# A change to a kernel

A Trainium2 kernel in raw Bass. Each change is traced through the code before it is run; then its result is given, and at the end why.

## The inputs

From the reference program:

~~~python
D_MODEL = 2048
BATCH = 1
SEQ = 256
DEPTH = 1
MIX_WIDTH = D_MODEL
ATT_WIDTH = MIX_WIDTH // 2
HGRN_WIDTH = MIX_WIDTH - ATT_WIDTH
HEAD_DIM = 128
N_ATT_HEADS = ATT_WIDTH // HEAD_DIM
N_KV_GROUPS = 2
HEADS_PER_GROUP = N_ATT_HEADS // N_KV_GROUPS
KV_WIDTH = N_KV_GROUPS * HEAD_DIM
CMP_BLOCK = 32
CMP_STRIDE = 16
SEL_BLOCK = 64
N_SEL = 16
WINDOW = 512
Q_BLOCK = 64
FORCE_BONUS = 1.0e4
ROPE_THETA = 10000.0
HGRN_HEAD_DIM = 128
N_HGRN_HEADS = HGRN_WIDTH // HGRN_HEAD_DIM
HGRN_CHUNK = 64
N_EXPERT_GROUPS = 4
EXPERTS_PER_GROUP = 8
N_EXPERTS = N_EXPERT_GROUPS * EXPERTS_PER_GROUP
EXPERT_TOP_K = 2
D_EXPERT = 512
IN_COLS = ATT_WIDTH + 6 * KV_WIDTH + 3 * N_ATT_HEADS + 4 * HGRN_WIDTH
EPS = 1e-6
kernel_name = 'hybrid_nsa_hgrn2_hmoe_block'
_drawn_inputs = setup_inputs
def setup_inputs(seed: int = 0) -> dict:
    key = jax.random.key(seed)
    ks = jax.random.split(key, 32)
    f32 = jnp.float32
    def nrm(k, shape, scale):
        return jax.random.normal(k, shape, f32) * scale
    L, D = DEPTH, D_MODEL
    offset = jax.random.randint(ks[2], (BATCH, 1), 0, 1024, dtype=jnp.int32)
    return {
        'x': nrm(ks[0], (BATCH, SEQ, D), 1.0),
        'c': nrm(ks[1], (BATCH, D), 1.0),
        'positions': offset + jnp.arange(SEQ, dtype=jnp.int32)[None, :],
        'w_ada': nrm(ks[3], (L, D, 6 * D), 0.5 * D ** -0.5),
        'b_ada': nrm(ks[4], (L, 6 * D), 0.02),
        'g_pre_mix': 1.0 + nrm(ks[5], (L, D), 0.05),
        'g_post_mix': 1.0 + nrm(ks[6], (L, D), 0.05),
        'g_pre_ffn': 1.0 + nrm(ks[7], (L, D), 0.05),
        'g_post_ffn': 1.0 + nrm(ks[8], (L, D), 0.05),
        'w_in': nrm(ks[9], (L, D, IN_COLS), D ** -0.5),
        'w_out': nrm(ks[10], (L, MIX_WIDTH, D), MIX_WIDTH ** -0.5),
        'cmp_pe_k': nrm(ks[11], (L, CMP_BLOCK, HEAD_DIM), 0.02),
        'cmp_w1_k': nrm(ks[12], (L, CMP_BLOCK * HEAD_DIM, HEAD_DIM), (CMP_BLOCK * HEAD_DIM) ** -0.5),
        'cmp_w2_k': nrm(ks[13], (L, HEAD_DIM, HEAD_DIM), HEAD_DIM ** -0.5),
        'cmp_pe_v': nrm(ks[14], (L, CMP_BLOCK, HEAD_DIM), 0.02),
        'cmp_w1_v': nrm(ks[15], (L, CMP_BLOCK * HEAD_DIM, HEAD_DIM), (CMP_BLOCK * HEAD_DIM) ** -0.5),
        'cmp_w2_v': nrm(ks[16], (L, HEAD_DIM, HEAD_DIM), HEAD_DIM ** -0.5),
        'hgrn_lb_logits': nrm(ks[17], (L + 1, HGRN_WIDTH), 0.5),
        'hgrn_g_norm': 1.0 + nrm(ks[18], (L, HGRN_WIDTH), 0.05),
        'w_group': nrm(ks[19], (L, D, N_EXPERT_GROUPS), D ** -0.5),
        'b_group': nrm(ks[20], (L, N_EXPERT_GROUPS), 0.01),
        'w_router': nrm(ks[21], (L, D, N_EXPERTS), D ** -0.5),
        'b_router': nrm(ks[22], (L, N_EXPERTS), 0.01),
        'w_gate': nrm(ks[23], (L, N_EXPERT_GROUPS, EXPERTS_PER_GROUP, D, D_EXPERT), D ** -0.5),
        'w_up': nrm(ks[24], (L, N_EXPERT_GROUPS, EXPERTS_PER_GROUP, D, D_EXPERT), D ** -0.5),
        'w_down': nrm(ks[25], (L, N_EXPERT_GROUPS, EXPERTS_PER_GROUP, D_EXPERT, D), D_EXPERT ** -0.5),
    }
def setup_inputs(seed=0):
    import zlib
    import numpy as np
    out = dict(_drawn_inputs(seed))
    spreads = {}
    factors = {'g_post_ffn': 3.885,
     'cmp_pe_k': 64.0,
     'cmp_pe_v': 8.0,
     'b_group': 3.158,
     'b_router': 6.414}
    for name, (base, spread) in spreads.items():
        noise = np.random.default_rng([zlib.crc32(name.encode()), seed]).standard_normal(out[name].shape)
        drawn = base * np.exp(spread * noise) if base else spread * noise
        out[name] = jnp.asarray(drawn.astype(out[name].dtype))
    for name, factor in factors.items():
        out[name] = (out[name] * factor).astype(out[name].dtype)
    return out
~~~

## The kernel

This version passes the check below. Parts that the changes do not touch are left out, as marked.

~~~python
from contextlib import ExitStack
import numpy as np
import concourse.bass as bass
from concourse import mybir
ALU = mybir.AluOpType
ACT = mybir.ActivationFunctionType
AX = mybir.AxisListType.X
F32 = mybir.dt.float32
I32 = mybir.dt.int32
U32 = mybir.dt.uint32
P = 128
D = 2048
S = 256
TT = S // P
KT = D // P
# ... lines 16 to 20 left out
BLK = 512
NC_CMP = 15
CMP_LEN, CMP_STRIDE = 32, 16
NGRP, EPG = 4, 8
NE = NGRP * EPG
FE = 512
CAP = 64
# ... lines 28 to 32 left out
HB = 6
ADA_BLOCKS = 6 * D // BLK
# ... lines 35 to 59 left out
HEAD_TILES = 15
TURNS = (8, 14, 20)
CHUNKS = [(0, 4), (4, 4), (8, 4), (12, 2), (14, 2)]
BY_DVE = [k0 + i for k0, n in CHUNKS for i in range(n // 2)]
BY_ACT = [k0 + i for k0, n in CHUNKS for i in range(n // 2, n)]
HEAD_COL = COL_HQ + 128
C_ID, C_NEG, C_UP, C_LEV, C_CNEG, C_C01, C_IOTA, C_SUM, C_INVF = 0, 128, 256, 384, 576, 608, 640, 704, 864
# ... lines 67 to 74 stand in the diff
    t = np.zeros((P, C_COLS), np.float32)
    r = np.arange(P)
    t[:, C_ID:C_ID + P] = np.eye(P)
    t[:, C_NEG:C_NEG + P] = np.where(r[None, :] > r[:, None], NEG, 0.0)
    t[:, C_UP:C_UP + P] = r[:, None] < r[None, :]
    j, i = (r % 32)[:, None], np.arange(32)[None, :]
    for n, s in enumerate([16, 8, 4, 2, 1]):
# ... lines 82 to 113 left out
        self.sem = sem
        self.n = 0
class Lane:
# ... lines 117 to 119 left out
        self.last = None
    def do(self, ins, sig=None):
        sig = sig or self.own
        ins.then_inc(sig.sem, 1)
        sig.n = sig.n + 1
        self.last = (sig, sig.n)
    def settle(self):
        sig, n = self.last
        self.eng.wait_ge(sig.sem, n)
def block_kernel(nc, a, out):
    late_sums = nc.dram_tensor("late_sums", [4 * KT, P], F32, kind="Internal").ap()
    late_rows = nc.dram_tensor("late_rows", [4 * KT, P], F32, kind="Internal").ap()
    with ExitStack() as ctx:
# ... lines 133 to 135 left out
        def sig(name):
            if name in STAGE_OF:
                stages, n = STAGE_OF[name]
                counted = sig(stages)
                assert counted.n == n - 1, name
                return counted
            if name not in sems:
                sems[name] = Signal(ctx.enter_context(nc.semaphore(name)))
            return sems[name]
        def wait(eng, name, n=1):
            if name in STAGE_OF:
                name, n = STAGE_OF[name]
            eng.wait_ge(sig(name).sem, n)
        def inc(ins, name):
            counted = sig(name)
            ins.then_inc(counted.sem, 1)
            counted.n = counted.n + 1
        ring = sb("ring", [P, HB, 8, BLK])
# ... lines 154 to 156 left out
        body = sb("body", [P, 5120 + D + 2 * BLK + D])
        RN, RG1, wide, RG0 = body[:, 0:5120], body[:, 5120:7168], body[:, 7168:8192], body[:, 8192:10240]
        cst = sb("cst", [P, C_COLS])
        vec = sb("vec", [P, 2, P])
        vrow = RN[:, 0:256].rearrange("p (a b) -> p a b", a=2)
        head_sums = [wide[:, :], RN[:, 3584:4608]]
# ... lines 163 to 171 left out
        cwo = sb("cwo", [P, TT, NE])
        wk = sb("wk", [P, TT, 2])
        flag = sb("flag", [P, 1], I32)
# ... lines 175 to 178 left out
        wrt = RN[:, 0:576].rearrange("p (k c) -> p k c", k=KT)
        silc = RN[:, 2560:3072].rearrange("p (k c) -> p k c", k=KT)
        wg24 = RN[:, 3072:3584].rearrange("p (k c) -> p k c", k=KT)
# ... lines 182 to 188 left out
        vtok = RN[:, 0:1024].rearrange("p (b t c) -> p b t c", b=2, t=TT)
# ... lines 190 to 199 left out
        htok = RN[:, 1024:5120].rearrange("p (i t c) -> p i t c", i=4, t=TT)
        kT = RG0[:, :].rearrange("p (h t) -> p h t", h=NH)
        slot4, z = (ring[:, s, :, :].rearrange("p a b -> p (a b)") for s in (4, 5))
# ... lines 203 to 212 left out
        y_square, x2_square = RN[:, 3328:3328 + BLK], RN[:, 0:D]
        router_s = RN[:, 1024:1600].rearrange("p (k c) -> p k c", k=KT)
        router_a = RN[:, 2304:3328].rearrange("p (k c) -> p k c", k=KT)
        halves_T = RN[:, 3840:3968]
        bias_sum, bias40, bias_diag = RN[:, 3968:4004], RN[:, 4008:4048], RN[0:36, 4052:4088]
        x2T = RT[:, 0:KT, :]
        h2T = x2T
        ysum = RT[:, KT:2 * KT, :].rearrange("p a b -> p (a b)").rearrange("p (t d) -> p t d", t=TT)
        tokT = RN[:, 0:2048].rearrange("p (k s) -> p k s", k=KT)
        onehot = RN[:, 2048:2304].rearrange("p (t s) -> p t s", t=TT)
        hid = RN[:, 2304:2816]
# ... lines 224 to 229 stand in the diff
        cw = cst[:, C_NEG:C_NEG + 2 * NE].rearrange("p (t e) -> p t e", t=TT)
        sel_rstd = cst[:, C_NEG + 2 * NE:C_NEG + 4 * NE].rearrange("p (t e) -> p t e", t=TT)
        rstd2 = st[:, 40:42]
        blocks_of = lambda w: w.rearrange("p (k c) -> p k c", c=BLK)
        ODD = [blocks_of(RT[:, 0:KT, :].rearrange("p a b -> p (a b)")), blocks_of(RH[:, :]), blocks_of(body[:, 4096:8192])]
        AHEAD = blocks_of(RT[:, KT:2 * KT, :].rearrange("p a b -> p (a b)"))
        dhid, dsil, dhidT = hid, sil, RN[:, 0:512]
        GB = [4, 5, 6]
# ... lines 238 to 240 left out
        bank = [ctx.enter_context(nc.psum_tensor(f"bank{i}", [P, BLK], F32)) for i in range(8)]
        def last_bank(i):
            return bank[LAST_BANKS[i % 4]][:, :]
# ... lines 244 to 251 left out
        def free(ins, name):
            ins.then_inc(sig(f"freed{PLACE[name][0]}").sem, 1)
# ... lines 254 to 259 left out
        def flat(name):
            s = PLACE[name][0]
            if s >= HB:
                return RT[:, 16 * (s - HB):16 * (s - HB) + 16, :].rearrange("p a b -> p (a b)")
            return ring[:, s, :, :].rearrange("p a b -> p (a b)")
# ... lines 265 to 267 left out
        def _(sp):
            def send(name, src):
                s, n = PLACE[name]
                if n:
                    sp.wait_ge(sig(f"freed{s}").sem, n)
                sp.dma_start(rows_of(name, src.shape[1], src.shape[2]), src).then_inc(sig(f"landed{s}").sem, 16)
# ... lines 274 to 278 left out
            def head(c, r):
                s, n = PLACE[("head", c, r)]
                k0, w = CHUNKS[c][0], CHUNKS[c][1] * P
                if n:
                    sp.wait_ge(sig(f"freed{s}").sem, n)
                dst = rows_of(("head", c, r), 4, 2 * w)
                for rows, landing in [(range(0, 2), f"landed{s}"), (range(2, 4), f"rest_landed{r}")]:
                    j0, j1 = rows[0], rows[-1] + 1
                    for m in range(2):
                        sp.dma_start(dst[:, j0:j1, m * w:(m + 1) * w],
                                     ada_k[:, 4 * r + j0:4 * r + j1, m * D + k0 * P:m * D + k0 * P + w]).then_inc(sig(landing).sem, 16)
# ... lines 290 to 295 left out
            def late(n):
                w, r = n // 4, n % 4
                send(("ada", n), ada_k[:, 4 * r:4 * r + 4, 2 * D + 1024 * w:2 * D + 1024 * (w + 1)])
# ... lines 299 to 301 left out
            sp.wait_ge(sig("small_loads_sent").sem, 1)
# ... lines 303 to 335 left out
            sp.wait_ge(sig("products").sem, 8)
# ... lines 337 to 347 left out
            wait(sp, "pc_ready")
# ... lines 349 to 374 left out
            def expert_halves(e):
                g, u, d = (w[bass.ds(e, 1)].rearrange("o p x -> p (o x)") for w in (wg, wu, wd))
                return [w[:, c:c + 4096] for w in (g, u, d) for c in (0, 4096)]
            def dst_of(s):
                return ring[:, s, :, :].rearrange("p a b -> p (a b)")
            def first_piece(s):
                wait(sp, f"freed{s}", len(SLOT_LOADS[s]))
                sp.dma_start(dst_of(s), expert_halves(0)[s]).then_inc(sig(f"expert_landed{s}").sem, 16)
            for s in (1, 0, 2):
                first_piece(s)
            wait(sp, "rows_sent", 16 * 8)
            wait(sp, "x_permuted1")
            odd = [w.rearrange("p k c -> p (k c)") for w in ODD]
            sp.dma_start(AHEAD.rearrange("p k c -> p (k c)"), expert_halves(1)[3]).then_inc(sig("ahead_landed").sem, 16)
            first_piece(4)
            wait(sp, "gate2_out", 16)
            sp.dma_start(odd[2], expert_halves(1)[2]).then_inc(sig("odd_landed2").sem, 16)
            for s in (3, 5):
                first_piece(s)
            used(sp, ("out", 3, 1))
            sp.wait_ge(sig("x2_ready").sem, 8)
            sp.dma_start(odd[1], expert_halves(1)[1]).then_inc(sig("odd_landed1").sem, 16)
            wait(sp, "logit_halves1")
            sp.dma_start(odd[0], expert_halves(1)[0]).then_inc(sig("odd_landed0").sem, 16)
            def first_pieces(e, q, which=range(3)):
                pieces = expert_halves(e + 2)
                for s in which:
                    sp.wait_ge(sig("expert_used").sem, e * HB + (s + 1))
                    dst, name = (odd[s], f"odd_landed{s}") if q else (dst_of(s), f"expert_landed{s}")
                    sp.dma_start(dst, pieces[s]).then_inc(sig(name).sem, 16)
            def last_pieces(e, used_of, pieces=range(3, HB)):
                for s in pieces:
                    sp.wait_ge(sig("expert_used").sem, used_of * HB + (s + 1))
                    sp.dma_start(dst_of(s), expert_halves(e)[s]).then_inc(sig(f"expert_landed{s}").sem, 16)
            first_pieces(0, 0)
            last_pieces(2, 0, (3,))
# ... lines 411 to 423 stand in the diff
            over = nc.sync.value_load(flag[0:1, 0:1], min_val=0, max_val=2 * S)
            wait(sp, "expert_used", NE * HB)
            with sp.If(over > 0):
                with sp.Fori(0, NE) as e:
                    sp.wait_ge(sig("dense_used").sem, e + 1)
                    for s, src in enumerate(expert_halves(e)):
                        sp.dma_start(dst_of(s), src).then_inc(sig(f"dense_landed{s}").sem, 16)
                    for s in range(HB):
                        sp.wait_ge(sig(f"dense_landed{s}").sem, e * 16 + 16)
                    sp.sem_inc(sig("dense_here").sem, 1)
            with sp.Else():
                sp.nop()
            for name, n, tt, c0, c1 in (("out_ready", 1, 0, 1536, D), ("first_out", 1, 0, 0, 512), ("first_out", 3, 0, 512, 1536),
                                        ("out_ready", 2, 1, 0, 1024), ("out_ready", 3, 1, 1024, 1536), ("out_ready", 4, 1, 1536, D)):
                sp.wait_ge(sig(name).sem, n)
                sp.dma_start(out[tt * P:(tt + 1) * P, c0:c1], x_t[:, tt, c0:c1]).then_inc(sig("stored").sem, 16)
            sp.wait_ge(sig("stored").sem, 96)
        @block.tensor
        def _(pe):
# ... lines 443 to 456 left out
            def first_mod(rs):
                for r in rs:
# ... lines 459 to 462 left out
                    for js, m in [(range(4), 0), (range(4), 1)] if r < 3 else [(range(2), 0), (range(2), 1), (range(2, 4), 0), (range(2, 4), 1)]:
                        if js[0] == 2:
                            wait(pe, "rest_landed3", 32)
                        for j in js:
                            last = mm(bank[5 + m][32 * j:32 * j + 32, :], silc[:, 4 * r + j, :], w[:, j, m * BLK:(m + 1) * BLK],
                                      start=r == 0, stop=r == 3, skip_group_check=True)
                    free(last, ("head", 0, r))
            def constant_products(n, first_chunk=False):
                for _ in range(n):
                    mm(bank[0 if first_chunk else 7][:, S + 64:2 * S], ident, cst[:, C_UP:C_UP + 192], start=first_chunk, stop=True,
                       skip_group_check=True)
            def head_columns(c):
# ... lines 475 to 481 left out
                for j in range(2 * n):
                    last = mm(bank[7][:, S + 2 * k0 + j:S + 2 * k0 + j + 1], head_sums[c % 2][:, j * P:(j + 1) * P], ones[:, 0:1], start=c == 0, stop=True,
                              skip_group_check=True)
                last.then_inc(sig("column_sums").sem, 1)
            def late_row(w, out):
                pe.wait_ge(sig("part_ready").sem, 5 + w + 1)
                for j in range(4):
                    last = mm(out[32 * j:32 * j + 32, :], ones[:, 0:32], late_sum[w][:, j * S:(j + 1) * S], start=True, stop=True,
                              skip_group_check=True)
# ... lines 491 to 502 left out
            for c in range(5):
                k0, nk = CHUNKS[c]
                for k in range(k0, k0 + nk):
# ... lines 506 to 516 left out
                    for n, t in enumerate(tiles):
# ... lines 518 to 520 left out
                        last = mm(half_, w[:, k % 2, t * P:(t + 1) * P], hT[:, k, :],
                                  start=k == 0 and (t == 0 or t % 2 == 1), stop=k == KT - 1, skip_group_check=True)
# ... lines 523 to 528 left out
            for r in range(4):
                for j in range(4):
                    k = 4 * r + j
                    last = mm(bank[4][32 * j:32 * j + 32, 0:S], wg24[:, k, :], hT[:, k, :], start=r == 0, stop=r == 3,
                              skip_group_check=True)
# ... lines 534 to 544 left out
            def feature_steps(name, ks):
                for k in ks:
# ... lines 547 to 549 left out
                    for m in range(4):
                        last = mm(bank[PAIR[name][m // 2]][:, (m % 2) * S:(m % 2 + 1) * S], w[:, m * P:(m + 1) * P], hT[:, k, :],
                                  start=k == 0 and m % 2 == 0, stop=k == KT - 1, skip_group_check=True)
                    if k % 8 == 7:
                        free(last, (name, k // 8))
            def key_value_steps(name, ks):
                b, b2 = PAIR[name]
                for k in ks:
# ... lines 558 to 560 left out
                    for m in range(2):
                        mm(bank[b][:, m * S:(m + 1) * S], w[:, m * P:(m + 1) * P], hT[:, k, :],
                           start=k == 0 and m == 0, stop=k == KT - 1, skip_group_check=True)
                    for tt in range(TT):
                        last = mm(bank[b2][:, tt * S:(tt + 1) * S], hT[:, k, tt * P:(tt + 1) * P], w[:, 2 * P:4 * P],
                                  start=k == 0 and tt == 0, stop=k == KT - 1, skip_group_check=True)
                    if k % 8 == 7:
                        free(last, (name, k // 8))
            def token_steps(name, ks):
                for k in ks:
# ... lines 571 to 585 left out
            def level(n):
# ... lines 587 to 601 left out
                elif s == 64:
                    for tt in range(TT):
                        for h in range(NH):
                            t0 = tt * P
                            last = mm(bank[5][64 * tt:64 * tt + 64, h * 64:(h + 1) * 64], zh[:, h, t0:t0 + 64], zh[:, h, t0 + 64:t0 + P],
                                      start=True, stop=True, skip_group_check=True)
                elif s == 32:
                    for h in range(NH):
                        for tt in range(TT):
                            for q in range(2):
                                t0 = tt * P + q * 64
                                last = mm(bank[3][64 * q:64 * q + 32, (tt * NH + h) * 32:(tt * NH + h + 1) * 32],
                                          zh[:, h, t0:t0 + 32], zh[:, h, t0 + 32:t0 + 64], start=True, stop=True,
                                          skip_group_check=True)
                else:
                    for h in range(NH):
                        for tt in range(TT):
                            for q in range(4):
# ... lines 620 to 622 left out
                                last = mm(bank[4 + n % 2][32 * q:32 * q + 32, (tt * NH + h) * 32:(tt * NH + h + 1) * 32],
                                          kk, qq, start=True, stop=True, skip_group_check=True)
# ... lines 625 to 721 left out
            def gate_steps(unit, ks):
# ... lines 723 to 732 left out
                elif ks[-1] == KT - 1:
# ... lines 734 to 775 left out
            def out_steps(n, h, tts=(0, 1), ks=range(8)):
                landed(pe, ("out", n, h))
                for tt in tts:
                    for k in range(8 * h + ks[0], 8 * h + ks[-1] + 1):
# ... lines 780 to 785 left out
                if 1 in tts and ks[-1] == 7:
# ... lines 787 to 809 left out
            def logits(tt, cs=range(4)):
# ... lines 811 to 816 left out
                for c in cs:
# ... lines 818 to 821 left out
                    for k in range(4 * c, 4 * c + 4):
                        half_ = 64 * (k % 2)
                        last = mm(bank[2][half_:half_ + 64, P + tt * P:2 * P + tt * P], router_a[:, k, :], x2T[:, k, tt * P:(tt + 1) * P],
                                  start=k < 2, stop=k >= KT - 2, skip_group_check=True)
                if cs[-1] == 3:
                    inc(last, f"logit_halves{tt}")
            def logits_summed(tt):
                wait(pe, f"halves_copied{tt}")
                inc(mm(bank[2][:, 64 * tt:64 * tt + 40], halves_T, cst[:, C_TWO:C_TWO + 40], start=True, stop=True,
                       skip_group_check=True), f"logits{tt}")
# ... lines 832 to 880 left out
            for m in range(3):
                for k in range(4 * m, 4 * m + 4):
                    mm(bank[GB[m]][:, (k % 4) * P:(k % 4 + 1) * P], x_t[:, 0, k * P:(k + 1) * P], onehot[:, 0, :],
                       start=k % 4 == 0, stop=False, skip_group_check=True)
# ... lines 885 to 907 left out
            for m in range(3):
                for k in range(4 * m, 4 * m + 4):
                    last = mm(bank[GB[m]][:, (k % 4) * P:(k % 4 + 1) * P], x_t[:, 1, k * P:(k + 1) * P], onehot[:, 1, :],
                              start=False, stop=True, skip_group_check=True)
                last.then_inc(sig("gathered").sem, 1)
            def scatter(n, pieces=range(8)):
                if pieces[0] == 0:
                    pe.wait_ge(sig("ohwT_copied").sem, n)
                    pe.wait_ge(sig("rows_copied").sem, n * 4 + 2)
                for i in pieces:
# ... lines 918 to 920 left out
                    mm(bank[4 + i % 4][:, :], ohwT[:, tt * P:(tt + 1) * P], rows[:, c * BLK:(c + 1) * BLK],
                       start=True, stop=True).then_inc(sig("scattered").sem, 1)
            def row_blocks(n, q, w, ks=range(8), used=1):
                for i in ks:
                    k = 8 * (n % 2) + i
                    c = CAP * (k % 2)
                    last = mm(bank[n // 2][c:c + CAP, :], tokT[:, k, q * CAP:(q + 1) * CAP], w[:, i, :],
                              start=k < 2, stop=k >= KT - 2, skip_group_check=True)
                if ks[-1] == 7 and used:
                    last.then_inc(sig("expert_used").sem, used)
            def hidden_T(b=0):
                for f in range(4):
                    last = tr(bank[b][:, f * P:(f + 1) * P], hid[:, f:4 * P:4], ident)
                last.then_inc(sig("hiddenT").sem, 1)
            def first_rows(c):
                mm(bank[FIRST_BANKS[c]][:, :], ident, y[:, 0, c * BLK:(c + 1) * BLK], start=True, stop=False, skip_group_check=True)
            def first_sum(c):
# ... lines 938 to 943 stand in the diff
                    if n < 3:
                        pe.wait_ge(sig(f"odd_landed{n}").sem, 16 * (p + 1))
                    else:
                        pe.wait_ge(sig("expert_landed3").sem, 16 * e)
                    row_blocks(n, 1, ODD[n] if n < 3 else ring[:, n, :, :])
                pe.wait_ge(sig("ohw").sem, p + 1)
                for tt in range(TT):
                    last = tr(bank[7][:, tt * P:(tt + 1) * P], ohw[:, tt, :], ident)
                last.then_inc(sig("ohwT").sem, 1)
                wait(pe, "y_first")
                first_rows(0)
                wait(pe, "flag_ready")
# ... lines 956 to 974 stand in the diff
                pe.wait_ge(sig("ohwT_copied").sem, n)
                for i in range(8):
                    tt, c = i // 4, LAST_COLS[i % 4]
                    if i < 2:
                        pe.wait_ge(sig("last_rows").sem, i + 1)
                    if i == 2:
                        pe.wait_ge(sig("rows_copied").sem, n * 4 + 1)
                    if i >= 4:
                        pe.wait_ge(sig("scatter_added").sem, (n - 1) * 8 + (i - 3))
                    mm(last_bank(i), ohwT[:, tt * P:(tt + 1) * P], rows[:, c * BLK:(c + 1) * BLK],
                       start=True, stop=True).then_inc(sig("scattered").sem, 1)
            def pair(p, gather_next, scatter_last=True):
                for q in range(2):
                    e = p * 2 + q
                    if q == 1 and not gather_next:
# ... lines 990 to 995 left out
                    for n in range(4):
# ... lines 997 to 1002 left out
                        elif q == 0:
                            pe.wait_ge(sig(f"expert_landed{n}").sem, p * 16 + 16)
                        else:
                            pe.wait_ge(sig(f"odd_landed{n}").sem, p * 16 + 16)
                        w = AHEAD if ahead and n == 3 else ODD[n] if q == 1 and n < 3 else ring[:, n, :, :]
# ... lines 1008 to 1038 left out
                    hidden_T(FIRST_HIDDEN if first else 0)
                    if first:
                        wait(pe, "odd_landed1", 16)
                        row_blocks(1, 1, ODD[1], range(4))
                    if q == 0 and scatter_last:
                        scatter(p, range(6, 8))
                    if q == 1:
# ... lines 1046 to 1060 stand in the diff
            over = pair(NE // 2 - 1, False)
            with pe.If(over > 0):
                pe.wait_ge(sig("last_rows").sem, 2)
                pe.wait_ge(sig("rows_copied").sem, 2 * NE + 1)
                wait(pe, "gathered_used", 4 * (NE // 2))
                wait(pe, "scatter_added", 8 * (NE // 2 - 1))
                for tt in range(TT):
# ... lines 1068 to 1078 left out
                with pe.Fori(0, NE) as e:
                    pe.wait_ge(sig("dense_here").sem, e + 1)
                    for tt in range(TT):
                        c = e * 2 + tt
                        for s in range(2):
                            for k in range(KT):
                                last = mm(bank[s][:, :], h2T[:, k, tt * P:(tt + 1) * P], ring[:, 2 * s + k // 8, k % 8, :],
# ... lines 1086 to 1092 left out
                        for n in range(4):
                            for k in range(4):
                                wdn = ring[:, 4 + k // 2, :, :].rearrange("p (k a) b -> p k (a b)", k=2)[:, k % 2, :]
                                last = mm(bank[4 + n][:, :], dhidT[:, k * P:(k + 1) * P], wdn[:, n * BLK:(n + 1) * BLK],
# ... lines 1097 to 1104 left out
            last_scatter(NE // 2)
# ... lines 1106 to 1109 left out
        def _(act):
# ... lines 1111 to 1123 left out
            for tt in range(TT):
                wait(act, f"x_in{tt}", 16)
                do(fn(RH[:, tt * D:(tt + 1) * D], x_t[:, tt, :], ACT.Square, accum_out=st[:, tt:tt + 1]), sig("x_squares"))
            wait(act, "x_var")
            do(fn(st[:, 4:6], st[:, 2:4], ACT.Sqrt), sig("x_sd"))
            for m in range(0, 8, 2):
                wait(act, "x1_T", m + 1)
                do(fn(hT[:, 2 * m:2 * m + 2, :], bank[1 + m % 4][:, :], ACT.Copy), sig("x1_copied0"))
            used(act, ("head", 0, 3))
            do(fn(wide[:, 0:BLK], bank[5][:, :], ACT.Copy), sig("shift_row"))
            for c, (k0, nk) in enumerate(CHUNKS):
                wait(act, "column_sums", c + 1)
                do(fn(mod[:, 0:2 * KT].rearrange("p (n k) -> p n k", n=2)[:, :, k0:k0 + nk],
                      bank[7][:, S + 2 * k0:S + 2 * k0 + 2 * nk].rearrange("p (n k) -> p n k", n=2), ACT.Copy), sig("mod_copied"))
# ... lines 1138 to 1160 left out
            def send_row(w, src):
                wait(act, "late_sums", w + 1)
                do(fn(late_sum[w][:, 0:S], src, ACT.Copy), sig("rows_taken"))
# ... lines 1164 to 1171 left out
            def take(name, half_, dst):
                if half_ == 0:
                    used(act, (name, 1))
                do(fn(dst, bank[PAIR[name][half_]][:, :], ACT.Copy), sig("block_taken"))
# ... lines 1176 to 1195 left out
            def turn(n):
# ... lines 1197 to 1201 left out
                for half_, other in ((slice(0, 64), slice(64, P)), (slice(64, P), slice(0, 64))):
                    do(fn(bank[5 - n % 2][half_, :].rearrange("p (a t) -> p a t", a=2), RT[other, c0:c0 + 2, :], ACT.Copy),
                       sig("turned") if half_.start else None)
# ... lines 1205 to 1219 left out
            for tt in range(TT):
                do(fn(orec[:, tt, 0:BLK], bank[3 + 2 * tt][:, :], ACT.Copy), sig(f"rec_taken{tt}"))
# ... lines 1222 to 1232 left out
            def gate_taken(unit):
# ... lines 1234 to 1238 left out
                do(fn(htok[:, 2 + unit // 2, tt, :], bank[2][:, :], ACT.Copy), sig("gate_taken"))
            send_row(3, bank[0][:, S:2 * S])
            exps(0)
            for h in range(NH):
# ... lines 1243 to 1248 left out
                if h > 0:
# ... lines 1250 to 1252 left out
                    do(fn(RT[:, TQ + h - 1, :], bank[0][:, 0:S], ACT.Copy), sig("oT_copied"))
                wait(act, "probsT0", h + 1)
                do(fn(probsT[:, h % 2, 0, :], bank[1][:, 0:384], ACT.Copy), sig("probsT_copied0"))
# ... lines 1256 to 1264 left out
            do(fn(RT[:, TQ + NH - 1, :], bank[0][:, 0:S], ACT.Copy), sig("oT_copied"))
# ... lines 1266 to 1270 left out
            for tt in range(TT):
                wait(act, "recT", 4 * tt + 2)
                do(fn(RT[:, NH:NH + 4, tt * P:(tt + 1) * P],
                      bank[OUT_BANKS[2 + tt][0]][:, :].rearrange("p (h t) -> p h t", h=4), ACT.Copy), sig("recT_copied"))
            for tt in range(TT):
                wait(act, f"x_again{tt}", 16)
                do(fn(by_rows(x_t[:, tt, :]), in_rows(x_stage), ACT.Copy), sig(f"x_permuted{tt}"))
# ... lines 1278 to 1288 left out
            def x2T_copies(tt):
                for c in (0, 1):
                    wait(act, "x2_T", 4 * tt + c + 1)
                    do(fn(x2T[:, 4 * c:4 * c + 4, tt * P:(tt + 1) * P],
                          bank[X2_BANKS[4 * tt + c]][:, :].rearrange("p (k t) -> p k t", k=4), ACT.Copy), sig("x2T_act"))
# ... lines 1294 to 1311 left out
            y_squares(3, 1)
            second_norm(1)
            x2T_copies(1)
            x2_squares(1)
            wait(act, "group_shift")
            for tt in range(TT):
                do(fn(rt[:, 208 + 4 * tt:212 + 4 * tt], lg[tt][:, 0:NGRP], ACT.Exp, bias=rt[:, 216 + tt:217 + tt],
# ... lines 1319 to 1328 stand in the diff
                fn(sil[64:128, :], hid[0:64, :], ACT.Silu).then_inc(sig("silu").sem, 1)
                if q == 1:
                    act.wait_ge(sig("ohwT").sem, p + 1)
                    fn(ohwT, bank[7][:, 0:S], ACT.Copy).then_inc(sig("ohwT_copied").sem, 1)
# ... lines 1333 to 1356 stand in the diff
                        act.wait_ge(sig("dense_gu").sem, e * 2 + (tt + 1))
                        fn(dsil[:, :], bank[0][:, :], ACT.Silu).then_inc(sig("dense_silu").sem, 1)
            with act.Else():
                act.nop()
            act.nop()
            def first_out(c):
                wait(act, "first_summed", c + 1)
                do(fn(x_t[:, 0, c * BLK:(c + 1) * BLK], bank[FIRST_BANKS[c]][:, :], ACT.Copy), sig("first_out"))
            do(fn(st[:, 12:13], ones[:, 0:1], ACT.Sqrt))
            for i in range(8):
                act.wait_ge(sig("scatter_added").sem, 8 * (NE // 2 - 1) + i + 1)
                c0 = LAST_COLS[i % 4] * BLK
                src = last_bank(i) if i in IN_BANK else ysum[:, i // 4, c0:c0 + BLK]
                do(fn(ring[:, 4, :, :].rearrange("p a b -> p (a b)")[:, i * BLK:(i + 1) * BLK], src, ACT.Square,
# ... lines 1371 to 1376 left out
                if i == 5:
                    wait(act, "first_rstd")
                    do(fn(first_diag, ident, ACT.Copy, scale=st[:, 8:9]), sig("first_diag"))
# ... lines 1380 to 1382 left out
        def _(pool):
# ... lines 1384 to 1421 left out
            pool.dma_start(RG0[:, :], late_rows[0:KT, :].rearrange("(o k) p -> o (k p)", o=1).to_broadcast([P, D]))\
# ... lines 1423 to 1454 left out
            for i in range(6):
                pool.wait_ge(sig("scatter_added").sem, 8 * (NE // 2 - 1) + i + 1)
# ... lines 1457 to 1460 left out
        def _(dve):
# ... lines 1462 to 1465 left out
            def step(ins, name=None):
                do(ins, sig(name) if name else None)
# ... lines 1468 to 1470 left out
            def head_piece(q, r):
# ... lines 1472 to 1477 left out
                for k in range(4):
# ... lines 1479 to 1481 left out
                    if r == 0 and k == 0:
                        ins = ts(acc_q, w[:, k, :], c, None, ALU.mult)
                    else:
                        ins = stt(acc_q, w[:, k, :], c, acc_q, ALU.mult, ALU.add)
                    if k < 3:
                        step(ins)
                    else:
                        free(ins, ("head", q, r))
# ... lines 1490 to 1492 left out
            def wide_quarter(n):
# ... lines 1494 to 1501 left out
                for k in range(4):
                    c = silv[:, 4 * r + k:4 * r + k + 1]
                    if r == 0 and k == 0:
                        ins = ts(acc_w, w[:, k, :], c, None, ALU.mult)
                    else:
                        ins = stt(acc_w, w[:, k, :], c, acc_w, ALU.mult, ALU.add)
                    if k < 3:
                        step(ins)
                    else:
                        free(ins, ("ada", n))
# ... lines 1512 to 1539 left out
            step(ts(st[:, 2:4], st[:, 0:2], 1.0 / D, EPS, ALU.mult, ALU.add), "x_var")
# ... lines 1541 to 1657 left out
            def rope(n):
# ... lines 1659 to 1661 left out
                wait(dve, "turned", n + 1)
# ... lines 1663 to 1795 left out
            do(tt_op(router_a[:, :, 8:40], wrt[:, :, NGRP:36], over_columns(aff[:, 2, :], NE), ALU.mult))
            do(ts(bias_diag, ident[0:36, 0:36], brt[:, 0:1], None, ALU.mult))
            step(v.reduce_sum(bias_sum, router_s.rearrange("p k c -> p c k"), AX), "router_folded")
            def first_norm(tt):
                wait(dve, "y_squares", 6 + 2 * tt)
                step(v.reduce_sum(st[:, 2 + tt:3 + tt], st[:, 20 + 4 * tt:24 + 4 * tt], AX))
                step(ts(st[:, 2 + tt:3 + tt], st[:, 2 + tt:3 + tt], 1.0 / D, EPS, ALU.mult, ALU.add), f"y_var{tt}")
# ... lines 1803 to 1810 left out
            def second_norm(tt):
                wait(dve, f"x2_squares{tt}")
                step(ts(st[:, 4 + tt:5 + tt], st[:, 4 + tt:5 + tt], 1.0 / D, EPS, ALU.mult, ALU.add), f"x2_var{tt}")
# ... lines 1814 to 1828 left out
            def route(tt):
# ... lines 1830 to 1845 left out
                step(ts(oh[:, tt, 0, :], iota[:, 0:NE], num[:, 1:2], None, ALU.is_equal))
                step(stt(sel[:, tt, :], iota[:, 0:NE], num[:, 2:3], oh[:, tt, 0, :], ALU.is_equal, ALU.add), f"chosen{tt}")
                do(ts(sel_rstd[:, tt, :], sel[:, tt, :], rstd2[:, tt:tt + 1], None, ALU.mult))
                do(ts(oh[:, tt, 1, :], iota[:, 0:NE], num[:, 2:3], None, ALU.is_equal))
# ... lines 1850 to 1863 left out
            def onehot_tile(n, tt):
                for q in range(2):
                    e = (n - 1) * 2 + q
                    last = ts(onehot[:, tt, q * CAP:(q + 1) * CAP], iota, rank[:, tt, bass.ds(e, 1)], sel_rstd[:, tt, bass.ds(e, 1)],
# ... lines 1868 to 1885 left out
            def tokens(n, ms=range(4)):
                for m in ms:
                    dve.wait_ge(sig("gathered").sem, (n - 1) * 4 + (m + 1))
                    for k in range(4 * m, 4 * m + 4):
                        ins = ts(tokT[:, k, :], bank[GB[m % 3]][:, (k % 4) * P:(k % 4 + 1) * P], aff[:, 2, k:k + 1], aff[:, 3, k:k + 1],
                                 ALU.mult, ALU.add)
                    ins.then_inc(sig("gathered_used").sem, 1)
# ... lines 1893 to 1900 left out
            step(stt(over_rt, rank[:, :, :], float(CAP), sel[:, :, :], ALU.is_ge, ALU.mult))
# ... lines 1902 to 1906 left out
            step(stt(cwo[:, :, :], rank[:, :, :], float(CAP), cw, ALU.is_ge, ALU.mult))
            def weighted_onehot(n):
                if not isinstance(n, int) or n > 1:
                    dve.wait_ge(sig("ohwT").sem, n - 1)
                for tt in range(TT):
                    for q in range(2):
                        e = (n - 1) * 2 + q
                        ins = ts(ohw[:, tt, q * CAP:(q + 1) * CAP], iota, rank[:, tt, bass.ds(e, 1)], cw[:, tt, bass.ds(e, 1)],
                                 ALU.is_equal, ALU.mult)
                ins.then_inc(sig("ohw").sem, 1)
            def add_scattered(n, pieces, first=False):
                for i in pieces:
                    dve.wait_ge(sig("scattered").sem, (n - 1) * 8 + (i + 1))
# ... lines 1920 to 1925 stand in the diff
                    if q == 0:
                        weighted_onehot(p + 1)
                    if q == 1 and gather_next:
                        onehot_pair(p + 2)
# ... lines 1930 to 1941 stand in the diff
                    if q == 1 and gather_next:
# ... lines 1943 to 1961 stand in the diff
            dve.sem_inc(sig("rows_copied").sem, 1)
            dve.sem_inc(sig("flag_ready").sem, 1)
            pair(0, True, False)
            pair(1, True, first=True)
            with dve.Fori(2, NE // 2 - 1) as p:
                pair(p, True)
            over = pair(NE // 2 - 1, False)
            with dve.If(over > 0):
                for tt in range(TT):
                    ts(x_t[:, tt, :], x_t[:, tt, :], rstd2[:, tt:tt + 1], None, ALU.mult).then_inc(sig("dense_x").sem, 1)
                for i in range(8):
                    wait(dve, "dense_xT", i + 1)
                    for j in range(4):
                        k = 4 * (i % 4) + j
                        ins = ts(h2T[:, k, (i // 4) * P:(i // 4 + 1) * P], bank[2 + i % 2][:, j * P:(j + 1) * P],
                                 aff[:, 2, k:k + 1], aff[:, 3, k:k + 1], ALU.mult, ALU.add)
                    ins.then_inc(sig("dense_x_copied").sem, 1)
                with dve.Fori(0, NE) as e:
                    for tt in range(TT):
# ... lines 1981 to 1987 left out
                        for n in range(4):
                            w = ysum[:, tt, n * BLK:(n + 1) * BLK]
                            ins = tt_op(w, w, bank[4 + n][:, :], ALU.add)
                        ins.then_inc(sig("dense_added").sem, 1)
                dve.wait_ge(sig("dense_added").sem, 2 * NE)
# ... lines 1993 to 1995 left out
            def last_var(tt):
                dve.wait_ge(sig("ysum_squares").sem, 4 * tt + 4)
                step(v.reduce_sum(st[:, 8 + tt:9 + tt], st[:, 20 + 4 * tt:24 + 4 * tt], AX))
                step(ts(st[:, 8 + tt:9 + tt], st[:, 8 + tt:9 + tt], 1.0 / D, EPS, ALU.mult, ALU.add), f"ysum_var{tt}")
# ... lines 2000 to 2004 left out
            for i in range(8):
                dve.wait_ge(sig("scattered").sem, 8 * (NE // 2 - 1) + i + 1)
# ... lines 2007 to 2015 left out
            last_sum(0, 3 * BLK, D)
# ... lines 2017 to 2019 left out
            do(tt_op(x_t[:, 1, 3 * BLK:D], last_bank(IN_BANK[0]), RG1[:, 3 * BLK:D], ALU.mult))
# ... lines 2021 to 2025 left out
            last_sum(1, 1536, D)
def kernel(**inputs):
# ... lines 2028 to 2030 left out
    arrays = {
# ... lines 2032 to 2042 left out
        "b_router": lay["b_router"].reshape(NE, 1),
        "w_gate": lay["w_gate"].reshape(NE, D, FE),
        "w_up": lay["w_up"].reshape(NE, D, FE),
        "w_down": lay["w_down"].reshape(NE, FE, D),
# ... lines 2047 to 2057 left out
    out = nc.dram_tensor("out_0", (S, D), F32, kind="ExternalOutput").ap()
    block_kernel(nc, aps, out)
    r = _run(nc, [feeds], core_ids=[0])
    return r.results[0]["out_0"].reshape(1, S, D)
~~~

## The check

Each version is built for the chip and then run in the instruction-level simulator with its race detector on. The run must end, and the outputs must be finite and agree with the reference within bounds. A version can fail by a data race, a semaphore race, a deadlock, NaN or inf, wrong values, a read of memory that it has not written, or a refusal by the build. The simulator fills memory that was never written with NaN and refuses most reads of bytes that still belong to an earlier tile.

## Change 1, to the kernel above

~~~diff
--- before.py
+++ after.py
@@ -67,8 +67,9 @@
 C_TWO, C_COLS = 865, 905
 LAST_COLS = (0, 2, 1, 3)
 IN_BANK = (7, 6)
-LAST_BANKS = (6, 7, 2, 3)
-FIRST_BANKS = (4, 5, 0)
+LAST_BANKS = (6, 7, 3, 1)
+FIRST_BANKS = (4, 5, 2)
+LATE = (NE - 2) * HB
 V_C, V_BADA, V_GPRE1 = 0, 16, 112
 V_LB0, V_LB1, V_PEK, V_PEV, V_ROWS = 0, 8, 16, 48, 80
 def constant_table():
@@ -224,6 +225,7 @@
         sil = RN[:, 2816:3328]
         hidT = RN[:, 3328:3584]
         first_diag = hid[:, 0:P]
+        last_hidT = RN[:, 2048:2304]
         ohw = RN[:, 3584:3840].rearrange("p (t s) -> p t s", t=TT)
         ohwT = RN[:, 3840:4096]
         rows = RG0[:, :]
@@ -411,13 +413,21 @@
             last_pieces(1, 0, (4, 5))
             first_pieces(1, 1)
             last_pieces(2, 1, (4, 5))
-            for e in range(2, NE - 2):
+            for e in range(2, NE - 3):
                 behind = sum(e >= t for t in TURNS)
                 first_pieces(e, e % 2, range(3 - behind))
                 last_pieces(e + 1, e)
                 first_pieces(e, e % 2, range(3 - behind, 3))
-            last_pieces(NE - 1, NE - 2)
-            sp.wait_ge(sig("expert_used").sem, (NE - 1) * HB + 3)
+            last_pieces(NE - 2, NE - 3, (3, 4))
+            first_pieces(NE - 3, 1)
+            last_pieces(NE - 1, NE - 2, (3,))
+            last_pieces(NE - 2, NE - 3, (5,))
+            sp.wait_ge(sig("expert_used").sem, LATE + 5)
+            sp.dma_start(dst_of(4), expert_halves(NE - 1)[4]).then_inc(sig("expert_landed4").sem, 16)
+            for k in (2, 3):
+                sp.dma_start(dst_of(0)[:, (k - 2) * D:(k - 1) * D], expert_halves(NE - 1)[5][:, (k - 2) * D:(k - 1) * D])\
+                    .then_inc(sig(f"expert_landed{k - 2}").sem, 16)
+            sp.wait_ge(sig("expert_used").sem, LATE + 8)
             sp.dma_start(RG1[:, :], late_rows[3 * KT:4 * KT, :].rearrange("(o k) p -> o (k p)", o=1).to_broadcast([P, D]))\
                 .then_inc(sig("gain2_in").sem, 16)
             wait(sp, "flag_ready")
@@ -938,6 +948,13 @@
                 pe.wait_ge(sig("gained").sem, LAST_COLS.index(c) + 1)
                 mm(bank[FIRST_BANKS[c]][:, :], first_diag, x_t[:, 0, c * BLK:(c + 1) * BLK], start=False, stop=True,
                    skip_group_check=True).then_inc(sig("first_summed").sem, 1)
+            def down(turned, ks):
+                for k in ks:
+                    wdn = ring[:, 4 + k // 2, :, :].rearrange("p (k a) b -> p k (a b)", k=2)[:, k % 2, :]
+                    for n in (0, 2, 1, 3):
+                        last = mm(bank[2 + n % 2][64 * (n // 2):64 * (n // 2) + 64, :], turned[:, k * CAP:(k + 1) * CAP],
+                                  wdn[:, n * BLK:(n + 1) * BLK], start=k == 0, stop=k == 3, skip_group_check=True)
+                last.then_inc(sig("expert_used").sem, 1)
             def last_expert(p):
                 e = 2 * p + 1
                 for n in range(4):
@@ -956,19 +973,22 @@
                 over = nc.tensor.value_load(flag[0:1, 0:1], min_val=0, max_val=2 * S)
                 pe.wait_ge(sig("hidden").sem, e + 1)
                 hidden_T()
+                pe.wait_ge(sig("expert_landed5").sem, e * 16)
+                down(hidT, (2, 3))
                 first_rows(1)
-                pe.wait_ge(sig("rows_copied").sem, e * 2 + 2)
                 pe.wait_ge(sig("hiddenT_copied").sem, e + 1)
-                for b, ks in ((0, (0, 1)), (1, (0, 1)), (0, (2, 3)), (1, (2, 3))):
+                pe.wait_ge(sig("expert_landed4").sem, e * 16 + 16)
+                for b, ks in ((0, (0, 1)), (1, (0, 1)), (0, (2,)), (1, (2,)), (0, (3,)), (1, (3,))):
+                    if b == 0 and ks[0] >= 2:
+                        pe.wait_ge(sig(f"expert_landed{ks[0] - 2}").sem, 16 * (p + 2))
                     for k in ks:
-                        if b == 0 and k % 2 == 0:
-                            pe.wait_ge(sig(f"expert_landed{4 + k // 2}").sem, e * 16 + 16)
-                        wdn = ring[:, 4 + k // 2, :, :].rearrange("p (k a) b -> p k (a b)", k=2)[:, k % 2, :]
+                        wdn = ring[:, 0 if k >= 2 else 4, :, :].rearrange("p (k a) b -> p k (a b)", k=2)[:, k % 2, :]
                         for n in (b, b + 2):
-                            last = mm(bank[2 + b][64 * (n // 2):64 * (n // 2) + 64, :], hidT[:, k * CAP:(k + 1) * CAP],
+                            last = mm(bank[1 - b][64 * (n // 2):64 * (n // 2) + 64, :], last_hidT[:, k * CAP:(k + 1) * CAP],
                                       wdn[:, n * BLK:(n + 1) * BLK], start=k == 0, stop=k == 3, skip_group_check=True)
-                    if ks[0] == 2:
+                    if ks[0] == 3:
                         last.then_inc(sig("expert_used").sem, 1)
+                pe.wait_ge(sig("rows_copied").sem, 2 * NE)
                 first_rows(2)
                 return over
             def last_scatter(n):
@@ -1046,15 +1066,9 @@
                         gather_part(p + 2, 3)
                     pe.wait_ge(sig("rows_copied").sem, e * 2 + 2)
                     pe.wait_ge(sig("hiddenT_copied").sem, e + 1)
-                    for k in range(4):
-                        if k % 2 == 0:
-                            pe.wait_ge(sig(f"expert_landed{4 + k // 2}").sem, e * 16 + 16)
-                        wdn = ring[:, 4 + k // 2, :, :].rearrange("p (k a) b -> p k (a b)", k=2)[:, k % 2, :]
-                        for n in (0, 2, 1, 3):
-                            last = mm(bank[2 + n % 2][64 * (n // 2):64 * (n // 2) + 64, :], hidT[:, k * CAP:(k + 1) * CAP],
-                                      wdn[:, n * BLK:(n + 1) * BLK], start=k == 0, stop=k == 3, skip_group_check=True)
-                        if k % 2 == 1:
-                            last.then_inc(sig("expert_used").sem, 1)
+                    for m in range(2 if gather_next else 1):
+                        pe.wait_ge(sig(f"expert_landed{4 + m}").sem, e * 16 + 16)
+                        down(hidT, (2 * m, 2 * m + 1))
             pair(0, True, False)
             with pe.Fori(1, NE // 2 - 1) as p:
                 pair(p, True)
@@ -1319,10 +1333,10 @@
                       accum_out=rt[:, 218 + tt:219 + tt]))
             do(fn(rt[:, 220:222], rt[:, 220:222], ACT.Exp), sig("route_exp"))
             act.sem_inc(sig("rows_copied").sem, 1)
-            def expert_act(p, q, last=False):
+            def hidden_act(p, q, gate_used):
                 e = p * 2 + q
                 hidden_bank = bank[FIRST_HIDDEN if isinstance(p, int) and e == 0 else 0]
-                act.wait_ge(sig("expert_used").sem, e * HB + 2)
+                act.wait_ge(sig("expert_used").sem, gate_used)
                 fn(sil[0:64, :], bank[0][64:128, :], ACT.Copy).then_inc(sig("gate_half").sem, 1)
                 act.wait_ge(sig("gate_sum").sem, e + 1)
                 fn(sil[0:64, :], hid[0:64, :], ACT.Silu)
@@ -1333,24 +1347,28 @@
                 act.wait_ge(sig("hiddenT").sem, e + 1)
                 fn(sil[:, 0:4 * CAP].rearrange("p (f s) -> p f s", f=4), hidden_bank[:, :].rearrange("p (f s) -> p f s", f=4)[:, :, CAP:P],
                    ACT.Copy).then_inc(sig("half_copied").sem, 1)
-                if last:
-                    wait(act, "flag_ready")
-                    over = nc.scalar.value_load(flag[0:1, 0:1], min_val=0, max_val=2 * S)
-                act.wait_ge(sig("expert_used").sem, e * HB + (5 if last else 6))
+            def rows_act(q, all_used):
+                act.wait_ge(sig("expert_used").sem, all_used)
                 for n in range(2):
                     ins = fn(rows[64 * q:64 * q + 64, n * 1024:n * 1024 + BLK], bank[2][64 * n:64 * n + 64, :], ACT.Copy)
-                    if last:
-                        ins.then_inc(sig("last_rows").sem, 1)
-                if last:
-                    return over
                 ins.then_inc(sig("rows_copied").sem, 1)
+            def expert_act(p, q):
+                e = p * 2 + q
+                hidden_act(p, q, e * HB + 2)
+                rows_act(q, e * HB + 6)
             for q in range(2):
                 expert_act(0, q)
             with act.Fori(1, NE // 2 - 1) as p:
                 for q in range(2):
                     expert_act(p, q)
-            expert_act(NE // 2 - 1, 0)
-            over = expert_act(NE // 2 - 1, 1, True)
+            hidden_act(NE // 2 - 1, 0, LATE + 2)
+            hidden_act(NE // 2 - 1, 1, LATE + 7)
+            rows_act(0, LATE + 10)
+            wait(act, "flag_ready")
+            over = nc.scalar.value_load(flag[0:1, 0:1], min_val=0, max_val=2 * S)
+            act.wait_ge(sig("expert_used").sem, LATE + 11)
+            for n in range(2):
+                fn(rows[64:128, n * 1024:n * 1024 + BLK], bank[1][64 * n:64 * n + 64, :], ACT.Copy).then_inc(sig("last_rows").sem, 1)
             with act.If(over > 0):
                 with act.Fori(0, NE) as e:
                     for tt in range(TT):
@@ -1920,6 +1938,11 @@
                     w = ysum[:, i // 4, (i % 4) * BLK:(i % 4 + 1) * BLK]
                     ins = v.tensor_copy(w, bank[4 + i % 4][:, :]) if first else tt_op(w, w, bank[4 + i % 4][:, :], ALU.add)
                     ins.then_inc(sig("scatter_added").sem, 1)
+            def rows_copy(q, all_used, full):
+                dve.wait_ge(sig("expert_used").sem, all_used)
+                for n in range(2):
+                    ins = v.tensor_copy(rows[64 * q:64 * q + 64, n * 1024 + BLK:(n + 1) * 1024], full[64 * n:64 * n + 64, :])
+                ins.then_inc(sig("rows_copied").sem, 1)
             def pair(p, gather_next, scatter_last=True, first=False):
                 for q in range(2):
                     e = p * 2 + q
@@ -1930,12 +1953,12 @@
                     dve.wait_ge(sig("gate_half").sem, e + 1)
                     tt_op(hid[0:64, :], bank[0][0:64, :], sil[0:64, :], ALU.add).then_inc(sig("gate_sum").sem, 1)
                     if q == 1 and not gather_next:
-                        dve.wait_ge(sig("expert_used").sem, e * HB + 2)
+                        dve.wait_ge(sig("expert_used").sem, LATE + 7)
                         for tt in range(TT):
                             do(v.tensor_copy(in_rows(y[:, tt, :]), by_rows(x_t[:, tt, :])), None if tt else sig("y_first"))
                         settle()
                     dve.wait_ge(sig("silu").sem, e + 1)
-                    dve.wait_ge(sig("expert_used").sem, e * HB + 4)
+                    dve.wait_ge(sig("expert_used").sem, e * HB + 4 if gather_next else LATE + (4, 9)[q])
                     tt_op(hid[:, :], bank[1][:, :], sil[:, :], ALU.mult).then_inc(sig("hidden").sem, 1)
                     if q == 0 and scatter_last:
                         add_scattered(p, range(6), first)
@@ -1943,19 +1966,19 @@
                         tokens(p + 2, range(3))
                     dve.wait_ge(sig("half_copied").sem, e + 1)
                     hidden_bank = bank[FIRST_HIDDEN if isinstance(p, int) and e == 0 else 0]
-                    parts = [w.rearrange("p (f s) -> p f s", f=4) for w in (hidT, hidden_bank[:, :], sil[:, 0:4 * CAP])]
+                    parts = [w.rearrange("p (f s) -> p f s", f=4)
+                             for w in (hidT if gather_next or q == 0 else last_hidT, hidden_bank[:, :], sil[:, 0:4 * CAP])]
                     tt_op(parts[0], parts[1][:, :, 0:CAP], parts[2], ALU.add).then_inc(sig("hiddenT_copied").sem, 1)
                     if q == 0 and scatter_last:
                         add_scattered(p, range(6, 8), first)
                     if q == 1 and gather_next:
                         tokens(p + 2, range(3, 4))
-                    if q == 1 and not gather_next:
-                        over = nc.vector.value_load(flag[0:1, 0:1], min_val=0, max_val=2 * S)
-                    dve.wait_ge(sig("expert_used").sem, e * HB + 6)
-                    for n in range(2):
-                        ins = v.tensor_copy(rows[64 * q:64 * q + 64, n * 1024 + BLK:(n + 1) * 1024], bank[3][64 * n:64 * n + 64, :])
-                    ins.then_inc(sig("rows_copied").sem, 1)
+                    if gather_next:
+                        rows_copy(q, e * HB + 6, bank[3])
                 if not gather_next:
+                    rows_copy(0, LATE + 10, bank[3])
+                    over = nc.vector.value_load(flag[0:1, 0:1], min_val=0, max_val=2 * S)
+                    rows_copy(1, LATE + 12, bank[0])
                     return over
             wait(dve, "over_sum")
             step(v.tensor_copy(flag[:, :], bank[7][:, 192:193]), "over_read")
~~~

### Trace

1. Hunks in order.
 - Constants: `LAST_BANKS` (6,7,2,3) to (6,7,3,1); `FIRST_BANKS` (4,5,0) to (4,5,2); `LATE = (NE-2)*HB` = 180.
 - `last_hidT = RN[:, 2048:2304]`, the columns of `onehot`.
 - SP: the load tail is reordered; the last expert's down piece 5 goes into ring slot 0 on `expert_landed0/1`; the gain2 wait becomes 188.
 - PE: `down`; in `last_expert`, expert 30's second down half is moved in, and expert 31's sums go to banks 1 and 0; `pair` is cut to one half when `not gather_next`.
 - ACT: `hidden_act`, `rows_act`, rows read from bank 1.
 - DVE: `rows_copy`, thresholds `LATE + ...`, `last_hidT`.

2. Count of `expert_used` in the last pair. Before expert 30 the count is 180. Expert 30 gives row blocks 0..3, so 181 to 184, then one `down(hidT,(0,1))`, 185. In `last_expert(15)` the four row blocks give 186 to 189, `down(hidT,(2,3))` gives 190, the b=0 group at k=3 gives 191 and the b=1 group 192. The order of n in `last_expert` matters: `for n in range(4)` gives gate at 187 and up at 189. ACT waits for `LATE + 7`=187 for the gate, DVE for `LATE + (4, 9)[q]`=189 for the up, both 10 and 11, 12 match. Total 192 = `NE * HB`, as the SP wait demands.

3. SP loop by hand. Before: e=2..29, then `last_pieces(31, 30)`. Now e=2..28, then e=29 is written out. Old e=29: `first_pieces(29,1)` loads expert 31's 0..2 to odd, `last_pieces(30,29)`. New: pieces 3,4 of 30 wait 174+4, 174+5; `first_pieces(29,1)` waits 175 to 177 and fills odd; piece 3 of 31 waits 180+4=184; piece 5 of 30 waits 174+6=180. Issue on one queue: piece 5 of expert 30 is issued only after `expert_used` ≥ 184. Does expert 30 reach 184 without piece 5? Its row blocks need `expert_landed0..2` at 256 and `expert_landed3` at e*16+16, from pieces 0..2 issued at e=28 and piece 3 above. They do not need slot 5. Then `down(hidT,(0,1))` needs `expert_landed4` only. No cycle.

4. Landing counts. `expert_landed5` before the change was e*16+16 for expert e. Expert 0 gives 16; experts 1..30 each add 16, so expert 30 completes at 496 = 31*16. The wait in `last_expert` is `e * 16` with e=31: 496. It matches. `expert_landed4` for 31: 512 = e*16+16. `expert_landed3` in `last_expert` waits 16*e = 496, though piece 3 of expert 31 would be number 32 at slot 3. Expert 1's piece 3 went to `AHEAD` on `ahead_landed`, so slot 3 has one load fewer: 496 is expert 31's. Slots 4, 5: expert 1's pieces came by `last_pieces(1, 0, (4, 5))`, so the count 512 stands. Slots 0..2 even: experts 0,2,..,30, 16 loads, 256. The new loads bring `expert_landed0` and `expert_landed1` to 272 = 16*(p+2) with p=15, 16*17=272. Match.

5. Is slot 0 free when written? Issue waits `LATE + 5`=185; slot 0 held gate rows of expert 30, whose last reader is row block 0 at 181. Slot 4 is read by `down(hidT,(0,1))`, 185. Both k halves land in slot 0 columns 0:2048 and 2048:4096, and PE reads `ring[:, 0 if k >= 2 else 4]` with index k%2: k=2 takes the first half, k=3 the second. Source columns `(k-2)*D` of `[5]` match.

6. The semaphore of two DMAs: expert 30's load on `expert_landed0` had been waited by PE before 181, so no mixing. Issue of the 272 loads follows 185.

7. PSUM by bank. Expert 30's down sums are in banks 2 and 3: start at k=0 in `pair`, then k=2,3 in `last_expert`. Between them `last_expert` writes banks 0 and 1 by `row_blocks` (n//2), bank 7 by transposes, bank 4 by `first_rows(0)`, and bank 0 by `hidden_T()`. None touches 2 or 3. But does bank 7 or anything in `pair`'s q=0, such as scatter pieces 6,7, use 2 or 3? `scatter` uses 4 + i%4. The partial sum keeps its bits.

8. Does `row_blocks` for expert 31 overwrite bank 0 before DVE has read expert 30's hidden transpose? PE waited `hiddenT_copied` ≥ 31 in `pair` before the first `down`, so DVE's read is done, and DVE's includes ACT's `half_copied`. Bank 1 was read by DVE for `hidden` 31, earlier. Closed by that wait.

9. `hidT` lifetime. `down(hidT, (2,3))` for 30 runs after `hidden_T()` of 31; DVE writes 31 into `last_hidT`, not `hidT`. So no overwrite. `last_hidT` covers onehot's 256 columns; onehot's last readers are the gathers for pair 16, finished in the loop trip p=14, and DVE's `tokens` waits `gathered`. Last onehot writer is DVE itself, and PE's gathers wait for its `onehot` increment. In `dense`, `dhidT` is RN 0:512, fine. tokT is RN 0:2048, disjoint.

10. `hid` and `sil` for expert 31: DVE writes `hid[0:64]` after `gate_half` 32; PE's `hidden_T` read of 30 is ordered by `hiddenT`. ACT writes `sil[0:64]` for 31 after 187; DVE's read of sil for 30 (`hiddenT_copied` 31) precedes PE's expert-31 row blocks. Row copies used to sit between; they supplied ordering only for `rows`.

11. `rows` writes. `rows_act(0, 190)` writes rows partitions 0:64, formerly at 186. Readers: scatter(15) for pair 14, pieces 6,7 in `pair` q=0 before `down`. PE order puts these before 185. The wait `rows_copied` ≥ e*2+2 = 62 in `pair` q=0 stays: ACT seed 1 + DVE seed 1, + 2 per expert, 30 experts = 62. Then rows_act(0) and rows_copy(0) bring 64 = `2 * NE`; DVE's last brings 65. `last_scatter` waits `n*4+1` = 65 and `last_rows` 1, 2. Dense waits `2 * NE + 1` = 65. Match. Could 65 be met otherwise? ACT gives 1 in total for expert 30, DVE 2, so 65 needs all.

12. Banks 1 and 0 as outputs of expert 31. b=0 writes bank 1: last read by DVE `hidden` 32, ordered by PE's wait on `hidden` ≥ e+1. b=1 writes bank 0: the hidden transpose of 31, read by ACT and DVE, ordered by `hiddenT_copied` ≥ 32. The wait precedes. Reading engines: ACT takes bank 1 at 191 while PE writes bank 0 (b=1, k=3). Distinct. In the loop, PE order is (0,(2,)),(1,(2,)),(0,(3,)),(1,(3,)); bank 1 is finished at 191. DVE reads bank 0 at 192. ACT takes columns n*1024:+512 (n=0,1), the blocks 0 and 2, DVE the odd ones, matching b.

13. `first_rows(2)` writes bank 2 (`FIRST_BANKS[2]`). ACT reads bank 2 in `rows_act(0, 190)`; PE waits `rows_copied` ≥ 64, which needs both ACT's and DVE's copy for expert 30 (62 + 2, as DVE's next increment could come only after its own first; ACT's increment missing would give at most 62+2 if DVE does both `rows_copy(0)` and `rows_copy(1)`). Can 64 be met by DVE alone? DVE's `rows_copy(1, LATE + 12)` waits for 192, which PE issues before this wait. So 62 + DVE 0 + DVE 1 = 64 with ACT's read of bank 2 still pending. Is ACT held behind? ACT at 190 starts two copies; DVE at 190 two copies, value_load, wait 192, two more copies. Nothing orders ACT's bank-2 copies before DVE's second increment. `last_rows` is not waited before `first_rows(2)`.

14. Consequence of step 13: different increments can satisfy the wait. The passing code waited `e*2+2`=64 before expert 31's down writes, so DVE could not yet have reached its last increment; the moved wait loses that. On a timed run ACT would normally finish long before 192, since eight half-array matmuls lie between. But a happens-before detector would see PE's write to bank 2 ordered by a counter value that two sets meet.

15. Does another path order ACT's copy before `first_rows(2)`? PE waits after 190: `hiddenT_copied` 32, which needs ACT's `half_copied` 32, issued in `hidden_act` before `rows_act(0)`; so not after it. `expert_landed4/0/1` come from SP at ≥185. SP's `flag_ready` is unrelated. No path.

16. `last_bank`: scatter i=2,3 use banks 3, 1. i=2 waits 65, all copies of bank 3; i=3 bank 1 is read by ACT under `last_rows` 2, waited at i=1. i=0,1 use 6, 7. Closed. Dense banks 0,1,4..7,2,3 come after 65 and `last_rows` 2; `first_rows` 2 in bank 2 against the dense transposes `bank[2 + i % 2]`: dense x transposes overwrite it, but the dense branch runs only on overflow, lines omitted.

17. Forecast: all counts, slots and loads close, except the moved wait on `rows_copied` at 2 * NE, where DVE's two increments can stand in for ACT's one. That is an ambiguous semaphore wait on the PE before a write to bank 2, expected to be reported as a semaphore race before any value goes wrong.

Verdict before the run: it fails with a semaphore race (chance of passing: 24 in 100).

### Result

The version failed with a semaphore race.

~~~text
SemaphoreRace: DVE (I-5875) increments semaphore 205:rows_copied from 64 to 65 and is not ordered after PE (I-3437)'s wait for it >= 64, which can be met by Activation (I-4115) (incremented it to 64) and also by this update: on hardware the wait may pass after either.
~~~

## Trying a fix

Step 13 found it: DVE (I-5875), raising `rows_copied` from 64 to 65, is `rows_copy(1, LATE + 12)`; Activation (I-4115) is `rows_act(0, LATE + 10)`. PE's 64 wait (I-3437) must precede the matmuls that raise `expert_used` to 192, which orders DVE's last increment after it.

~~~diff
--- before.py
+++ after.py
@@ -980,4 +980,6 @@
                 pe.wait_ge(sig("expert_landed4").sem, e * 16 + 16)
                 for b, ks in ((0, (0, 1)), (1, (0, 1)), (0, (2,)), (1, (2,)), (0, (3,)), (1, (3,))):
+                    if b == 1 and ks[0] == 3:
+                        pe.wait_ge(sig("rows_copied").sem, 2 * NE)
                     if b == 0 and ks[0] >= 2:
                         pe.wait_ge(sig(f"expert_landed{ks[0] - 2}").sem, 16 * (p + 2))
@@ -989,5 +991,4 @@
                     if ks[0] == 3:
                         last.then_inc(sig("expert_used").sem, 1)
-                pe.wait_ge(sig("rows_copied").sem, 2 * NE)
                 first_rows(2)
                 return over
~~~

Before 192 only the two copies of expert 30 can lift `rows_copied` from 62 to 64, so the wait covers both reads before `first_rows(2)`. Both copies start at 190, which PE has already signalled, so no cycle appears. The final waits for 65 still need every increment. The remaining risk is a later bank or dense-branch fault hidden by the first report, partly in left-out lines. Chance of passing: 83 in 100.

The patched version passed the check.

The run confirms that the moved wait closes the race in the simulator; the patched version was not run on a chip. The patch cures the fault. It gives up one overlap: the two matmuls of the b=1, k=3 group now wait for expert 30's copies. "must precede" is too strong: with PE's wait left where change 1 put it, a wait of DVE for `rows_copied` ≥ 64 ahead of `rows_copy(1, LATE + 12)` would also give a safe order, since DVE's last increment would then come after the increments that PE's wait counts. That form was not run.

## Why change 1 failed

An increment that a wait for at least a count did not count is safe if it is ordered after the wait, or after the increments that the wait counted. That rule of the race check decides the case. The old place, ahead of expert 31's down matmuls, gave the first order.

On a chip, a late ACT would let `first_rows(2)` write bank 2 during ACT's read. The Trainium skill's page on PSUM calls that a collision, with error 1004 and mostly wrong data for the reader. That schedule is not run and unlikely, but possible.

The trace in hindsight. The forecast was right. Step 13 decided it, by asking "Can 64 be met by DVE alone?"; step 15 ruled out another path. Step 13 first says the wait "needs both ACT's and DVE's copy for expert 30", which is false and which the same step corrects. Step 14 is false in "eight half-array matmuls lie between": between 190 and 192 there are 4 + 4 + 2 + 2 + 2 + 2 = 16, besides `first_rows(1)`. Step 3 is false in putting expert 30's need of `expert_landed3` at e*16+16. By step 4's own count slot 3 has one load fewer, so expert 30's piece is complete at 480 = e*16, and a wait for 496 would need expert 31's piece, which is issued only after 184. Step 4's "the count 512 stands" holds for slot 4 only, since slot 5 now ends at 496. Step 10 is false in saying that the row copies "supplied ordering only for `rows`": in the passing code PE's wait for 64 also kept expert 31's down sums off banks 2 and 3 until expert 30's copies had read them. None of these slips touches the verdict. The message settles the doubt over the moved wait, and the patched version passed with that order restored. Step 16's doubt about the dense branch and bank 2 rests on left-out lines, and the message does not settle it.

To carry over. When a change touches a wait for at least a count on a counter that several engines raise, or the order of the increments around it, look at each increment that the wait does not count: it is safe if it is ordered after the wait, or after the increments that the wait counts, and it races if it is ordered after neither and can stand in for one that the wait counts. A total that matches is not enough.
